# A change to a kernel

A Trainium2 kernel in Tile for eight cores. Each change is traced through the code before it is run; then its result is given, and at the end why.

## The inputs

From the reference program:

~~~python
D_MODEL = 1024
BATCH = 1
SEQ = 1024
DEPTH = 1
MIX_WIDTH = D_MODEL
DIFF_WIDTH = MIX_WIDTH // 2
RET_WIDTH = MIX_WIDTH - DIFF_WIDTH
N_DIFF_HEADS = 4
DIFF_V_DIM = DIFF_WIDTH // N_DIFF_HEADS
DIFF_QK_DIM = DIFF_V_DIM // 2
N_RET_HEADS = 4
RET_V_DIM = RET_WIDTH // N_RET_HEADS
RET_QK_DIM = RET_V_DIM // 2
DIFF_QK_COLS = N_DIFF_HEADS * 2 * DIFF_QK_DIM
RET_QK_COLS = N_RET_HEADS * RET_QK_DIM
SPLIT_SIZES = (DIFF_QK_COLS, DIFF_QK_COLS, DIFF_WIDTH, RET_QK_COLS, RET_QK_COLS, RET_WIDTH, RET_WIDTH)
SPLIT_POINTS = (512, 1024, 1536, 1792, 2048, 2560)
IN_COLS = 3072
ROPE_THETA = 500000.0
ROPE_FRACTION = 4
RET_THETA = 10000.0
Q_BLOCK = 128
RET_CHUNK = 128
N_KEYS = 128
N_EXPERTS = N_KEYS * N_KEYS
PEER_HEADS = 8
PEER_TOPK = 16
PEER_KEY_DIM = 256
PEER_TOKEN_BLOCK = 128
EPS = 1e-6
kernel_name = 'hybrid_diffattn_retnet_peer_encoder'
_drawn_inputs = setup_float32
def setup_float32(seed: int = 0) -> dict:
    key = jax.random.key(0)
    ks = jax.random.split(key, 16)
    f32 = jnp.float32
    nrm = jax.random.normal
    x = nrm(ks[0], (BATCH, SEQ, D_MODEL), f32)
    attn_norm_g = 1.0 + 0.02 * nrm(ks[1], (DEPTH, D_MODEL), f32)
    w_in = nrm(ks[2], (DEPTH, D_MODEL, IN_COLS), f32) * D_MODEL ** -0.5
    diff_lambda = 0.1 * nrm(ks[3], (DEPTH, 4, DIFF_QK_DIM), f32)
    diff_norm_g = 1.0 + 0.02 * nrm(ks[4], (DEPTH, DIFF_V_DIM), f32)
    gammas = 1.0 - jnp.exp2(-5.0 - jnp.arange(N_RET_HEADS, dtype=f32))
    base = jnp.log(-jnp.log(gammas))
    ret_log_decay = base[None, None, :] + 0.05 * nrm(ks[5], (DEPTH, 2, N_RET_HEADS), f32)
    ret_norm_g = 1.0 + 0.02 * nrm(ks[6], (DEPTH, N_RET_HEADS, RET_V_DIM), f32)
    w_out = nrm(ks[7], (DEPTH, MIX_WIDTH, D_MODEL), f32) * MIX_WIDTH ** -0.5
    ffn_norm_g = 1.0 + 0.02 * nrm(ks[8], (DEPTH, D_MODEL), f32)
    peer_w_query = nrm(ks[9], (DEPTH, D_MODEL, PEER_HEADS * PEER_KEY_DIM), f32) * D_MODEL ** -0.5
    peer_sub_keys = nrm(ks[10], (DEPTH, PEER_HEADS, 2, N_KEYS, PEER_KEY_DIM // 2), f32) * (PEER_KEY_DIM // 2) ** -0.5
    peer_u = nrm(ks[11], (DEPTH, N_EXPERTS, D_MODEL), f32) * D_MODEL ** -0.5
    peer_v = nrm(ks[12], (DEPTH, N_EXPERTS, D_MODEL), f32) * PEER_HEADS ** -0.5
    final_norm_g = 1.0 + 0.02 * nrm(ks[13], (D_MODEL,), f32)
    return {'x': x, 'attn_norm_g': attn_norm_g, 'w_in': w_in, 'diff_lambda': diff_lambda,
            'diff_norm_g': diff_norm_g, 'ret_log_decay': ret_log_decay, 'ret_norm_g': ret_norm_g,
            'w_out': w_out, 'ffn_norm_g': ffn_norm_g, 'peer_w_query': peer_w_query,
            'peer_sub_keys': peer_sub_keys, 'peer_u': peer_u, 'peer_v': peer_v,
            'final_norm_g': final_norm_g}
def setup_float32(seed=0):
    import zlib
    import numpy as np
    out = dict(_drawn_inputs(seed))
    spreads = {}
    factors = {'diff_lambda': 5.582,
     'diff_norm_g': 10.19,
     'ret_norm_g': 11.058,
     'ffn_norm_g': 7.558,
     'final_norm_g': 20.765}
    for name, (base, spread) in spreads.items():
        noise = np.random.default_rng([zlib.crc32(name.encode()), seed]).standard_normal(out[name].shape)
        drawn = base * np.exp(spread * noise) if base else spread * noise
        out[name] = __import__('jax').numpy.asarray(drawn.astype(out[name].dtype))
    for name, factor in factors.items():
        out[name] = (out[name] * factor).astype(out[name].dtype)
    return out
def setup_inputs():
    return {k: jnp.asarray(v).astype(jnp.bfloat16) for k, v in setup_float32(0).items()}
~~~

## The kernel

This version passes the check below. Parts that the changes do not touch are left out, as marked.

~~~python
import math
import ml_dtypes
import numpy as np
import concourse.bass as bass
from concourse import mybir
BF = mybir.dt.bfloat16
F32 = mybir.dt.float32
I32 = mybir.dt.int32
ALU = mybir.AluOpType
ACT = mybir.ActivationFunctionType
AX = mybir.AxisListType
RG = [list(range(8))]
PSUM = bass.MemoryType.PSUM
DRAM = bass.MemoryType.DRAM
EPS = 1e-6
PAIRS = [(a, b) for a in range(16) for b in range(16 // (a + 1))]
NPAIR = len(PAIRS)
ND = 6
TD = 16 * ND
NS = 128 - TD
NP = NS // 2
NXB = 5
def input_shard_spec():
    e = (None, ("core_a", "core_b", "hbm"), None)
    return {"x": e}
# ... lines 26 to 53 left out
def kernel(tc, ins, outs):
    nc = tc.nc
    out = outs[0]
    V, S, P, T, Y = nc.vector, nc.scalar, nc.gpsimd, nc.tensor, nc.sync
# ... lines 58 to 68 left out
    MAN = {mybir.EngineType.PE, mybir.EngineType.DVE, mybir.EngineType.Activation}
    def after(inst, prev):
        tc.add_manual_dep(
            inst.ins, prev.ins.name, mybir.DependencyInfo(mybir.DependencyClass.Sync, mybir.DependencyReason.DATA), reason="gate"
        )
    def send(name, dst, src, kind, pat, **kw):
        with tc.collective(replica_groups=RG, shared_outs=[dst], sems=1, stream=name) as cc:
            n = cc.remote_dma_broadcast_einops(dst, src, remote_sem=cc.sems[0], **{kind: pat}, **kw)
            cc.wait_inc(cc.sems[0], n, acquire=[dst])
    with (
        tc.tile_pool(name="keep", bufs=1) as keep,
        tc.tile_pool(name="dram", bufs=1, space=DRAM) as dram,
        tc.tile_pool(name="sm", bufs=2, space=PSUM) as psm,
    ):
        cs = keep.tile([128, 256], BF, name="cs")
        ident, perm = cs[:, 0:128], cs[:, 128:256]
        core = keep.tile([128, 8], F32, name="core")
        lnb = keep.tile([128, 1], F32, name="lnb")
        irow = keep.tile([128, 128 + NPAIR], I32, name="irow")
        row = keep.tile([128, 512], BF, name="row")
        bones = keep.tile([128, 128], F32, name="bones")
        gfs = keep.tile([128, 128], BF, name="gfs")
        utpool = tc.tile_pool(name="utpool", bufs=1, side="right")
        UT = utpool.__enter__().tile([128, 8, 2048], BF, name="UT")
        wq = [keep.tile([128, 8, 256], BF, name=f"wq{h}") for h in range(8)]
        skT = keep.tile([128, 16, 128], BF, name="skT")
        xown = keep.tile([128, 1024], BF, name="xown")
        xm = keep.tile([128, 1024], F32, name="xm")
        xnT = keep.tile([128, 8, 128], BF, name="xnT")
        st = keep.tile([128, 16], F32, name="st")
        V.memset(lnb[:], math.log(0.125))
        S.activation(st[:, 0:1], lnb[:], ACT.Exp)
        nh = keep.tile([128, 1], F32, name="nh")
        V.memset(nh[:], -0.5)
        def powr(y, v):
            P.tensor_tensor(y, v, nh[:], ALU.pow)
        def newton(y, v, n):
            t = keep.tile([128, n], F32, name=f"nt{n}")
            V.tensor_scalar(t[:].bitcast(I32), v.bitcast(I32), 1, None, ALU.logical_shift_right)
            V.tensor_scalar(y.bitcast(I32), t[:].bitcast(I32), -1.0, float(0x5F3759DF), ALU.mult, ALU.add)
            for _ in range(2):
                V.tensor_tensor(t[:], y, y, ALU.mult)
                V.scalar_tensor_tensor(t[:], t[:], -0.5, v, ALU.mult, ALU.mult)
                V.scalar_tensor_tensor(y, t[:], 1.5, y, ALU.add, ALU.mult)
        with (
            tc.tile_pool(name="big", bufs=3, space=PSUM) as pbig,
            tc.tile_pool(name="ph1", bufs=1) as p1,
            tc.tile_pool(name="ph1b", bufs=2) as p1b,
            tc.tile_pool(name="ustage", bufs=6) as ust,
        ):
            Y.dma_start(out=xown[:], in_=x[:, :])
            wqk = p1.tile([128, 8, 2, 128], BF, name="wqk")
            wv = p1.tile([128, 8, 320], BF, name="wv")
            def wload(dst, col, n):
                return Y.dma_start(out=dst, in_=w_in[:, bass.ds(col, n)].rearrange("(t p) c -> p t c", p=128))
            gat = p1.tile([128, 16], BF, name="gat")
# ... lines 125 to 130 left out
            cst = p1.tile([128, 2048], BF, name="cst")
# ... lines 132 to 134 left out
            ld = p1.tile([128, 8], BF, name="ld")
            lamp = p1.tile([128, 256], BF, name="lamp")
            Y.dma_start(out=ld[:], in_=ins["ret_log_decay"].rearrange("a d h -> a (d h)").partition_broadcast(128))
            Y.dma_start(out=lamp[:], in_=ins["diff_lambda"].rearrange("a d h -> a (d h)").partition_broadcast(128))
            with tc.manual_schedule(engines=MAN):
                gatf = p1.tile([128, 8], F32, name="gatf")
                V.tensor_copy(gatf[:], gat[:, 0:8])
                jk0 = p1b.tile([128, 512], BF, name="raw")
                jk1 = p1b.tile([128, 512], BF, name="u1")
# ... lines 144 to 147 left out
                h = p1.tile([128, 1024], BF, name="h")
                V.tensor_scalar(h[:], xown[:], st[:, 3:4], None, ALU.mult)
                ps = psm.tile([128, 8, 128], BF, name="sm")
                for k in range(8):
                    T.transpose(ps[:, k, :], h[:, k * 128 : (k + 1) * 128], ident)
                xT = p1.tile([128, 8, 128], BF, name="xT")
# ... lines 154 to 156 left out
                pw = pbig.tile([128, 1024], F32, name="big")
                for i in range(24):
                    T.matmul(pw[:, 0:512], lhsT=ident, rhs=cst[:, 0:512], start=True, stop=True)
                hT = keep.tile([128, 8, 8, 128], BF, name="hT", tag="xe")
                send("h", hT[:].rearrange("p r k t -> p r (k t)"), xT[:].rearrange("p k t -> p (k t)"), "repeat", "R p f -> S p R f")
                W = 1408
                ldf = p1.tile([128, 8], F32, name="ldf")
                S.activation(ldf[:], ld[:], ACT.Exp)
                tmp8 = p1.tile([128, 2, 4], F32, name="tmp8")
                V.tensor_tensor(tmp8[:], ldf[:].rearrange("p (d h) -> p d h", d=2), core[:, None, 0:4].to_broadcast([128, 2, 4]), ALU.mult)
                lgs = p1.tile([128, 2], F32, name="lgs")
                V.reduce_sum(lgs[:], tmp8[:], axis=AX.X)
                V.tensor_scalar(lgs[:, 0:1], lgs[:, 0:1], -1.0, None, ALU.mult)
                delta_t = p1b.tile([128, 2048], F32, name="pt")
                e1_t = p1b.tile([128, 2048], F32, name="pt")
# ... lines 172 to 176 left out
                D = p1.tile([128, W], BF, name="D")
                wgate = S.activation(D[:], e1, ACT.Exp, bias=lnb[:])
                lprod = p1.tile([128, 2, 64], F32, name="lprod")
                lv = lamp[:].rearrange("p (i j d) -> p i j d", i=2, j=2)
                V.tensor_tensor(lprod[:], lv[:, :, 0], lv[:, :, 1], ALU.mult)
                lam2 = p1.tile([128, 2], F32, name="lam2")
                V.reduce_sum(lam2[:], lprod[:], axis=AX.X)
                S.activation(lam2[:], lam2[:], ACT.Exp)
                nlam = p1.tile([128, 1], F32, name="nlam")
# ... lines 186 to 190 left out
            qd = p1.tile([65, 1024], BF, name="qd")
            kd = p1.tile([65, 1024], BF, name="kd")
            qr = p1.tile([128, 1024], BF, name="qr")
            kr = p1.tile([128, 1024], BF, name="kr")
            P.memset(kd[64:65, :], 1.0)
            VV = p1.tile([128, 8, 324], BF, name="VV")
            snd = p1.tile([128, 8, 320], BF, name="snd")
            P.memset(VV[:, :, 320:321], 1.0)
            nmx = p1.tile([128, 8], BF, name="nmx")
            th = p1.tile([128, 8, 64], BF, name="th")
            krh = p1.tile([128, 512], BF, name="krh")
            Vrh = p1.tile([128, 4, 128], BF, name="Vrh")
            rp = p1.tile([128, 4, 1024], BF, name="rp")
# ... lines 204 to 206 left out
            def proj(w, hf):
                if hf == 0:
                    bigw[w] = pbig.tile([128, 1024], F32, name="big")
# ... lines 210 to 212 left out
                raw = p1b.tile([128, 512], BF, name="raw")
                S.copy(raw[:], ps)
                sl = slice(hf * 512, hf * 512 + 512)
                u1 = p1b.tile([128, 512], BF, name="u1")
                u2 = p1b.tile([128, 512], BF, name="u2")
# ... lines 218 to 220 left out
            def rope(w, hf):
                u1, u2 = ub[w, hf]
                ps2 = psm.tile([128, 512], F32, name="sm")
                T.matmul(ps2[:], lhsT=ident, rhs=u1[:], start=True, stop=False)
                T.matmul(ps2[:], lhsT=perm, rhs=u2[:], start=False, stop=True)
                sl = slice(hf * 512, hf * 512 + 512)
                dd, rr = ((qd, qr), (kd, kr))[w]
                S.copy(dd[0:64, sl], ps2[0:64, :])
                S.copy(rr[64:128, sl], ps2[64:128, :])
            def vproj(t):
                ps = psm.tile([128, 320], F32, name="sm")
                for k in range(8):
                    T.matmul(ps[:], lhsT=hT[:, t, k, :], rhs=wv[:, k, :], start=k == 0, stop=k == 7)
                S.copy(VV[:, t, 0:320], ps[:])
            def rowmax(t):
                ps = pbig.tile([128, 1024], F32, name="big")
                for n in range(2):
                    T.matmul(ps[:, n * 512 : n * 512 + 512], lhsT=qd[0:64, t * 128 : (t + 1) * 128], rhs=kd[0:64, n * 512 : n * 512 + 512], start=True, stop=True)
                V.tensor_reduce(nmx[:, t : t + 1], ps[:], AX.X, ALU.max, negate=True)
            def maxrow(hf):
                psr = psm.tile([1, 512], F32, name="sm")
                for t in range(4):
                    T.matmul(psr[:, t * 128 : (t + 1) * 128], lhsT=nmx[:, hf * 4 + t : hf * 4 + t + 1], rhs=ident, start=True, stop=True)
                S.copy(qd[64:65, hf * 512 : hf * 512 + 512], psr[:])
            pts = []
            def probs(hf, kk):
                ps = pbig.tile([128, 1024], F32, name="big")
                for n in range(2):
                    kt = kk * 2 + n
                    T.matmul(ps[:, n * 512 : n * 512 + 512], lhsT=kd[:, kt * 128 : (kt + 1) * 128], rhs=qd[:, hf * 512 : hf * 512 + 512], start=True, stop=True)
                S.activation(pts[hf][:, 2 * kk : 2 * kk + 2].rearrange("p a b -> p (a b)"), ps[:], ACT.Exp, scale=0.125)
            def pv(hf, tp):
                ps = psm.tile([128, 2, 132], F32, name="sm")
                for i in range(2):
                    for kt in range(8):
                        T.matmul(ps[:, i, 0:129], lhsT=pts[hf][:, kt, (tp * 2 + i) * 128 : (tp * 2 + i + 1) * 128], rhs=VV[:, kt, 192:321], start=kt == 0, stop=kt == 7)
                rs = p1b.tile([128, 2], F32, name="rs")
                V.reciprocal(rs[:], ps[:, :, 128])
                q0 = hf * 4 + tp * 2
                V.tensor_tensor(snd[:, q0 : q0 + 2, 0:128], ps[:, :, 0:128], rs[:, :, None].to_broadcast([128, 2, 128]), ALU.mult)
            def rscore(kt):
                ps = pbig.tile([128, 1024], F32, name="big")
                for n in range(2):
                    T.matmul(ps[:, n * 512 : n * 512 + 512], lhsT=krh[64:128, kt * 128 : (kt + 1) * 128], rhs=qr[64:128, n * 512 : n * 512 + 512], start=True, stop=True)
                o = 384 - kt * 128
                V.tensor_tensor(rp[:, kt], ps[:], D[:, o : o + 1024], ALU.mult)
            def rpv(tq):
                ps = psm.tile([128, 4, 128], F32, name="sm")
                for i in range(4):
                    t = tq * 4 + i
                    for kt in range(4):
                        T.matmul(ps[:, i], lhsT=rp[:, kt, t * 128 : (t + 1) * 128], rhs=Vrh[:, kt], start=kt == 0, stop=kt == 3)
                S.copy(snd[:, tq * 4 : tq * 4 + 4, 128:256], ps[:])
            with tc.manual_schedule(engines=MAN):
# ... lines 275 to 284 left out
                for hf in range(2):
                    ptt = p1b.tile([128, 8, 512], BF, name="pt")
# ... lines 287 to 329 left out
            def gdma(out, in_):
                after(Y.dma_start(out=out, in_=in_), gate)
            for j in range(6):
                ut = ust.tile([128, 1024], BF, name="ut")
                gdma(ut[:], u_in[j * 128 : (j + 1) * 128, :])
                utiles.append(ut)
            wo = p1.tile([128, 8, 1024], BF, name="wo")
# ... lines 337 to 340 left out
            gffb = p1.tile([128, 1024], BF, name="gffb")
# ... lines 342 to 345 left out
            gsl = p1.tile([8, 256], BF, name="gsl")
# ... lines 347 to 350 left out
            sk = p1.tile([128, 16, 128], BF, name="sk", tag="wqk")
            gdma(sk[:], ins["peer_sub_keys"][0].rearrange("h p n d -> n (h p) d"))
            for j in range(6, 8):
                ut = ust.tile([128, 1024], BF, name="ut")
# ... lines 355 to 358 left out
            def utrans(js, eng):
                ps = pbig.tile([128, 2, 8, 128], BF, name="big")
                for i, j in enumerate(js):
                    for k in range(8):
                        T.transpose(ps[:, i, k], utiles[j][:, k * 128 : (k + 1) * 128], ident)
                    (S.copy if eng is S else V.tensor_copy)(UT[:, :, j * 128 : (j + 1) * 128], ps[:, i])
            rcv = p1.tile([128, 8, 320], BF, name="rcv")
            send("a", rcv[:], snd[:], "rearrange", "R p S f -> S p R f")
            gmf = p1.tile([128, 8], F32, name="gmf")
            rv4 = rcv[:].rearrange("p (h m) f -> p h m f", m=2)
            mixt = p1.tile([128, 2048], BF, name="mixt", tag="cst")
            mix = mixt[:, 0:1024].rearrange("p (k t) -> p k t", k=8)
            mixT = mixt[:, 1024:2048].rearrange("p (k t) -> p k t", k=8)
            av = p1.tile([128, 4, 128], F32, name="av")
            ro = p1.tile([128, 4, 128], F32, name="ro")
            rstat = p1.tile([128, 4, 2], F32, name="rstat")
            vv = p1.tile([128, 8], F32, name="vv")
            rr = p1.tile([128, 8], F32, name="rr")
            ssa = p1.tile([128, 4], F32, name="ssa")
            xn = p1.tile([128, 1024], BF, name="xn", tag="h")
            nh4 = nh[:].to_broadcast([128, 4])
            with tc.manual_schedule(engines=MAN):
                V.tensor_scalar(gmf[:, 0:4], gat[:, 8:9].to_broadcast([128, 4]), 1.0 - lam_init, None, ALU.mult)
                V.tensor_scalar(gmf[:, 4:8], gat[:, 12:16], 0.5, None, ALU.mult)
                psx = [pbig.tile([128, 512], F32, name=f"px{n}", tag="big") for n in range(2)]
                def warm(n):
                    for _ in range(n):
                        T.matmul(psx[0][:], lhsT=ident, rhs=wo[:, 0, 0:512], start=True, stop=True)
# ... lines 387 to 392 left out
                for i in range(2):
                    ptt = p1b.tile([128, 4, 1024], BF, name="pt")
# ... lines 395 to 397 left out
                bss = [p1b.tile([128, 6], F32, name=f"bs{hh}", bufs=1) for hh in range(4)]
# ... lines 399 to 402 left out
                for hh in range(4):
                    jk = p1b.tile([128, 512], BF, name="raw")
# ... lines 405 to 412 left out
                ps = psm.tile([128, 4, 128], BF, name="sm")
# ... lines 414 to 424 left out
                def skt(g):
                    ps = psm.tile([128, 8, 128], BF, name="sm")
                    for k in range(8):
                        T.transpose(ps[:, k], sk[:, g * 8 + k], ident)
                    S.copy(skT[:, g * 8 : g * 8 + 8], ps[:])
                def wout(n, k):
                    T.matmul(psx[n][:], lhsT=mixT[:, k], rhs=wo[:, k, n * 512 : n * 512 + 512], start=k == 0, stop=k == 7)
                ps = psm.tile([128, 4, 128], BF, name="sm")
# ... lines 433 to 439 left out
                for n in range(2):
# ... lines 441 to 443 left out
                    if n == 0:
                        jk = p1b.tile([128, 512], BF, name="raw")
                        S.activation(jk[:], xm[:, 0:512], ACT.Square, accum_out=st[:, 4:5])
                jk = p1b.tile([128, 512], BF, name="u1")
# ... lines 448 to 454 left out
                for n in range(2):
                    ps = psm.tile([128, 4, 128], BF, name="sm")
# ... lines 457 to 459 left out
            xef = keep.tile([128, 8, 8, 128], BF, name="xe", tag="xe")
            xe = xef[:].rearrange("p r k t -> p (r k t)")[:, 0 : 64 * TD].rearrange("p (r k t) -> p r k t", r=8, k=8)
            send("x", xe, xnT[:, :, NS:128], "repeat", "R p k t -> S p R k t")
            xnd = dram.tile([NS, 1024], BF, name="xnd")
            Y.dma_start(out=xnd[:], in_=xn[0:NS, :])
            with tc.manual_schedule(engines=MAN):
# ... lines 466 to 468 left out
                ps = psm.tile([128, 128], F32, name="sm")
                T.matmul(ps[:], lhsT=gsl[:, 0:128], rhs=gsl[:, 128:256], start=True, stop=True)
                S.copy(gfs[:], ps[:])
        with (
            tc.tile_pool(name="big2", bufs=2, space=PSUM, reuse_waits="tile") as pbig,
            tc.tile_pool(name="acc", bufs=1, space=PSUM, reuse_waits="tile") as pacc,
            tc.tile_pool(name="ph2", bufs=1, reuse_waits="tile") as p2,
            tc.manual_schedule(engines=MAN | {mybir.EngineType.Pool}),
        ):
            H = p2.tile([128, 16, 8, TD], BF, name="H")
            vsb = p2.tile([128, 16, 1024], BF, name="vsb")
            selT = p2.tile([128, 3, 128], BF, name="selT")
            eid = p2.tile([128, NS], I32, name="eid")
            dots = p2.tile([128, NS], F32, name="dots")
            wd = p2.tile([128, NS, NS], BF, name="wd")
            P.memset(wd[:], 0.0)
            vx = p2.tile([128, 2, 1024], BF, name="vx")
            gfb = p2.tile([NS, 1024], BF, name="gfb")
            Y.dma_start(out=gfb[:], in_=ins["final_norm_g"][None, :].partition_broadcast(NS))
            ugate = []
            def uphase(j, hooks=()):
                hooks = list(hooks)
                ps = pbig.tile([128, 2, 512], F32, name="big")
                for n in range(2):
                    for k in range(8):
                        if k == 4 and hooks:
                            hooks.pop(0)()
                        ugate.append(T.matmul(ps[:, n, 0 : 4 * TD], lhsT=UT[:, k, j * 128 : (j + 1) * 128], rhs=xe[:, n * 4 : n * 4 + 4, k, :], start=k == 0, stop=k == 7))
                    if hooks:
                        hooks.pop(0)()
                S.activation(H[:, j].rearrange("p (n r) t -> p n (r t)", n=2), ps[:, :, 0 : 4 * TD], ACT.Gelu)
            with (
                tc.tile_pool(name="pt1", bufs=1, reuse_waits="tile") as pt1,
                tc.tile_pool(name="pt2", bufs=2, reuse_waits="tile") as pt2,
            ):
                sE = pt1.tile([128, 16, 128], F32, name="sE")
                v16 = pt1.tile([128, 8, 2, 16], F32, name="v16")
                qss = {}
                def query(g):
                    ps = psm.tile([128, 4, 128], F32, name="sm")
                    for i in range(4):
                        hp = g * 4 + i
                        for k in range(8):
                            T.matmul(ps[:, i], lhsT=wq[hp // 2][:, k, hp % 2 * 128 : hp % 2 * 128 + 128], rhs=xnT[:, k], start=k == 0, stop=k == 7)
                    qss[g] = pt2.tile([128, 4, 128], BF, name="qs")
                    S.copy(qss[g][:], ps[:])
                def score(g):
                    ps = pbig.tile([128, 4, 128], F32, name="sc", tag="big")
                    for i in range(4):
                        T.matmul(ps[:, i], lhsT=qss[g][:, i], rhs=skT[:, g * 4 + i], start=True, stop=True)
                    V.scalar_tensor_tensor(
                        sE[:, g * 4 : g * 4 + 4].bitcast(I32), ps[:].bitcast(I32), -128, lane[:, None, :].to_broadcast([128, 4, 128]), ALU.bitwise_and, ALU.bitwise_or
                    )
                def top16(t):
                    sx = [pt2.tile([128, 128], F32, name=f"sx{p}") for p in range(2)]
                    for p in range(2):
                        V.max(v16[:, t, p, 0:8], sE[:, t * 2 + p])
                    for p in range(2):
                        V.match_replace(sx[p][:], v16[:, t, p, 0:8], sE[:, t * 2 + p], -3e38)
                    for p in range(2):
                        V.max(v16[:, t, p, 8:16], sx[p][:])
# ... lines 530 to 545 left out
                idx = pt1.tile([128, 8, 2, 16], I32, name="idx")
                V.tensor_scalar(idx[:], v16[:].bitcast(I32), 127, None, ALU.bitwise_and)
                ixd = [pt1.tile([128, 8, 16, 2], BF, name=f"ix{p}") for p in range(2)]
                cand = pt1.tile([128, 8, NPAIR], F32, name="cand")
# ... lines 550 to 561 left out
                g16 = pt1.tile([128, 8, 16], F32, name="g16")
                for t in range(0, 8, 2):
                    cx = [pt2.tile([128, NPAIR], F32, name=f"cx{i}") for i in range(2)]
# ... lines 565 to 570 left out
                sel = pt1.tile([128, 3, 8, 16], BF, name="sel")
                ge = pt1.tile([128, 8, 16], F32, name="ge")
                V.tensor_tensor(ge[:], g16[:], g16[:, :, 0:1].to_broadcast([128, 8, 16]), ALU.subtract)
                S.activation(ge[:], ge[:], ACT.Exp)
                for j in range(3, 7):
                    uphase(j)
                ab = pt1.tile([128, 2, 8, 16], I32, name="ab")
                V.tensor_scalar(ab[:, 0], g16[:].bitcast(I32), 0xF0, 4, ALU.bitwise_and, ALU.logical_shift_right)
                V.tensor_scalar(ab[:, 1], g16[:].bitcast(I32), 15, None, ALU.bitwise_and)
                abf = pt1.tile([128, 2, 8, 16], BF, name="abf")
# ... lines 581 to 584 left out
                oh2 = pt1.tile([128, 2, 8, 16, 16], BF, name="oh2", tag="sE")
# ... lines 586 to 592 left out
                gs = pt1.tile([128, 8], F32, name="gs")
# ... lines 594 to 603 left out
                ps = psm.tile([128, 3, 128], BF, name="sm")
                for a in range(3):
                    T.transpose(ps[:, a], sel[:, a].rearrange("p h k -> p (h k)"), ident)
                V.tensor_copy(selT[:], ps[:])
            v_in = ins["peer_v"][0][bass.ds(pid * 2048, 2048), :].rearrange("(j p) d -> p j d", p=128)
            xmd = dram.tile([TD, 1024], F32, name="xmd")
            after(Y.dma_start(out=xmd[:], in_=xm[NS:128, :]), ugate[0])
            for j in range(0, 16, 4):
                after(Y.dma_start(out=vsb[:, j : j + 4], in_=v_in[:, j : j + 4]), ugate[0])
            V.scalar_tensor_tensor(eid[:], selT[:, 0, 0:NS], 128.0, selT[:, 1, 0:NS], ALU.mult, ALU.add)
            rep2v = rep2.rearrange("p (a b) -> p a b", b=2)
            grs, gss, abt, ugs, vgs, xbs = {}, {}, {}, {}, {}, {}
            pgc = tc.tile_pool(name="pg", bufs=1, reuse_waits="tile")
            pg = pgc.__enter__()
            psS = pacc.tile([NS, 1024], F32, name="psS")
            v_all = ins["peer_v"][0]
            def xload(i):
                if i >= NP:
                    return
                xbs[i] = p2.tile([128, 2, 1024], BF, name="xb", bufs=NXB)
                Y.dma_start(out=xbs[i][:].rearrange("p a d -> p (a d)"), in_=xnd[2 * i : 2 * i + 2, :].rearrange("(o a) d -> o (a d)", o=1).partition_broadcast(128))
            def gather(i, dst, src):
                for u in range(2):
                    P.indirect_dma_start(
                        out=dst[:, u], out_offset=None, in_=src[:, :],
                        in_offset=bass.IndirectOffsetOnAxis(ap=eid[:, 2 * i + u : 2 * i + u + 1].bitcast(mybir.dt.uint32), axis=0),
                    )
            def gu(i):
                if i < NP:
                    ugs[i] = keep.tile([128, 2, 1024], BF, name=f"ug{i}", tag=f"wq{2 + i % 3}")
                    gather(i, ugs[i], u_all)
            def gv(i):
                if i < NP:
                    vgs[i] = vx if i % 4 == 3 else keep.tile([128, 2, 1024], BF, name=f"vg{i}", tag=f"wq{5 + i % 4}")
                    gather(i, vgs[i], v_all)
            def dot(i):
                if i >= NP:
                    return
                t = 2 * i
                ug, xb = ugs[i], xbs[i]
                V.tensor_tensor(ug[:, 1], ug[:, 1], xb[:, 1], ALU.mult)
                S.activation(ug[:, 1], ug[:, 1], ACT.Copy, accum_out=dots[:, t + 1 : t + 2])
                V.tensor_tensor_reduce(ug[:, 0], ug[:, 0], xb[:, 0], 1.0, 0.0, ALU.mult, ALU.add, dots[:, t : t + 1])
                S.activation(dots[:, t : t + 2], dots[:, t : t + 2], ACT.Gelu)
            def step(i):
                gu(i + 3)
                if 0 <= i < NP:
                    t = 2 * i
                    V.tensor_tensor(wd[:].rearrange("p a b -> p (a b)")[:, t * (NS + 1) : (t + 1) * (NS + 1) + 1 : NS + 1], dots[:, t : t + 2], selT[:, 2, t : t + 2], ALU.mult)
                dot(i + 1)
                xload(i + 1 + NXB)
                gv(i + 2)
                if 1 <= i <= NP:
                    for t in range(2 * i - 2, 2 * i):
                        for n in range(2):
                            T.matmul(psS[:, n * 512 : n * 512 + 512], lhsT=wd[:, t], rhs=vgs[i - 1][:, t % 2, n * 512 : n * 512 + 512], start=t == 0, stop=t == NS - 1)
            def sparse_out():
                z = xm[0:NS, :]
                V.tensor_tensor(z, psS[:], z, ALU.add)
                sf = pg.tile([NS, 4], F32, name="sfs")
                fo = pg.tile([NS, 1024], BF, name="fos", tag="A", bufs=2)
                S.activation(fo[:], z, ACT.Square, accum_out=sf[:, 0:1])
                V.tensor_scalar(sf[:, 1:2], sf[:, 0:1], 1.0 / 1024, EPS, ALU.mult, ALU.add)
                P.tensor_tensor(sf[:, 2:3], sf[:, 1:2], nh[0:NS, :], ALU.pow)
                V.scalar_tensor_tensor(fo[:], z, sf[:, 2:3], gfb[:], ALU.mult, ALU.mult)
                fa = keep.tile([NS, 8, 1024], BF, name="fas", tag="xe")
                send("f2", fa[:], fo[:], "repeat", "R p f -> S p R f")
                Y.dma_start(out=out[0].rearrange("(r a) d -> a r d", a=128)[0:NS], in_=fa[:])
            def onehot(c):
                if c >= ND:
                    return
                A = pg.tile([128, 8, 128, 2], BF, name="A", bufs=2)
                B = pg.tile([128, 8, 128, 2], BF, name="B", bufs=2)
                rb = rep2v[:, None].to_broadcast([128, 8, 128, 2])
                def tokb(src):
                    return src.rearrange("p (t u) -> p t u", u=2)[:, :, None, :].to_broadcast([128, 8, 128, 2])
                tok = slice(NS + c * 16, NS + c * 16 + 16)
                V.tensor_tensor(A[:], rb, tokb(selT[:, 0, tok]), ALU.is_equal)
                V.tensor_tensor(B[:], rb, tokb(selT[:, 1, tok]), ALU.is_equal)
                V.tensor_tensor(B[:], B[:], tokb(selT[:, 2, tok]), ALU.mult)
                abt[c] = (A, B)
            def gates(c):
                if c >= ND:
                    return []
                A, B = abt[c]
                Gs = gss[c] = pg.tile([128, 128, 16], BF, name="Gs", bufs=2)
                def group(q):
                    ps = psm.tile([128, 4, 128], F32, name="sm")
                    for i in range(4):
                        t = q * 4 + i
                        T.matmul(ps[:, i], lhsT=B[:, t // 2, :, t % 2], rhs=A[:, t // 2, :, t % 2], start=True, stop=True)
                    S.copy(Gs[:, :, q * 4 : q * 4 + 4].rearrange("p i t -> p t i"), ps[:])
                return [lambda q=q: group(q) for q in range(4)]
            def gsend(c):
                if c >= ND:
                    return
                Gs = gss[c]
                grs[c] = keep.tile([128, 8, 256], BF, name=f"Gr{c}", tag=f"wq{c % 2}")
                send(f"g{c % 2}", grs[c][:], Gs[:].rearrange("p (s i) t -> p s (i t)", s=8), "rearrange", "R p S f -> S p R f")
            for i in range(NXB):
                xload(i)
            gu(0)
            gv(0)
            gu(1)
            onehot(0)
            uphase(7)
            step(-1)
            uphase(8, gates(0))
            step(0)
            onehot(1)
            uphase(9)
            step(1)
            gsend(0)
            uphase(10, gates(1))
            step(2)
            uphase(11)
            step(3)
            onehot(2)
            gsend(1)
            uphase(12)
# ... lines 724 to 726 left out
            uphase(14)
            step(6)
            uphase(15)
            utpool.__exit__(None, None, None)
            p3c = tc.tile_pool(name="ph3", bufs=1, side="right", reuse_waits="tile")
            p3bc = tc.tile_pool(name="ph3b", bufs=2, side="right", reuse_waits="tile")
            p3, p3b = p3c.__enter__(), p3bc.__enter__()
            xms = p3.tile([128, ND, 128], F32, name="xms")
            Y.dma_start(out=xms[:], in_=xmd[:].rearrange("(c t) (g n) -> (t g) c n", c=ND, g=8))
            yrs, ghs, ccs, psts = {}, {}, {}, {}
            def gh(c):
                if c >= ND:
                    return
                ghs[c] = p3b.tile([128, 16, 8, 16], BF, name="GH")
                g = grs[c][:].rearrange("p r (j t) -> p j r t", t=16)
                for js in (slice(0, 12), slice(12, 16)) if c == 0 else (slice(0, 16),):
                    V.tensor_tensor(ghs[c][:, js], g[:, js], H[:, js, :, c * 16 : c * 16 + 16], ALU.mult)
            def post_a(c):
                z = p3b.tile([128, 128], F32, name="z")
                sf = p3b.tile([128, 4], F32, name="sf")
                ccs[c].wait_inc(ccs[c].sems[1], nc.gpsimd.remote_dma_broadcast_local_sem_inc, acquire=[yrs[c][:]], block_collective=True)
                V.tensor_tensor(z[:], yrs[c][:], xms[:, c], ALU.add)
                jk = p3b.tile([128, 128], BF, name="jkz")
                S.activation(jk[:], z[:], ACT.Square, accum_out=sf[:, 0:1])
                return z, sf
            def post_b(c, z, sf):
                ps = psm.tile([128, 4], F32, name="sm")
                T.matmul(ps[:, 0:1], lhsT=bones[:], rhs=sf[:, 0:1], start=True, stop=True)
                V.tensor_scalar(sf[:, 1:2], ps[:, 0:1], 1.0 / 1024, EPS, ALU.mult, ALU.add)
                powr(sf[:, 2:3], sf[:, 1:2])
                fo = p3b.tile([128, 128], BF, name="fo")
                V.scalar_tensor_tensor(fo[:], z[:], sf[:, 2:3], gfs[:], ALU.mult, ALU.mult)
                fa = p3b.tile([128, 8, 128], BF, name="fa")
                send(f"f{c % 2}", fa[:], fo[:], "repeat", "R p f -> S p R f")
                Y.dma_start(out=out[0].rearrange("(r c t) (g n) -> c t g r n", c=8, t=16, g=8)[NS // 16 + c].rearrange("t g r n -> (t g) r n"), in_=fa[:])
            def vphase(c, hooks):
                ps = pbig.tile([128, 1024], F32, name="big")
                for n in range(2):
                    for j in range(16):
                        if hooks.get((n, j)):
                            hooks[n, j]()
                        if c > 1 and n == 0 and j == 14:
                            post_b(c - 2, *psts[c - 2])
                        T.matmul(ps[:, n * 512 : n * 512 + 512], lhsT=ghs[c][:, j].rearrange("p r t -> p (r t)"), rhs=vsb[:, j, n * 512 : n * 512 + 512], start=j == 0, stop=j == 15)
                if c:
                    psts[c - 1] = post_a(c - 1)
                yp = p3b.tile([128, 1024], BF, name="yp")
                S.copy(yp[:, 0:512], ps[:, 0:512])
                (V.tensor_copy if c == ND - 1 else S.copy)(yp[:, 512:1024], ps[:, 512:1024])
                yrs[c] = p3b.tile([128, 128], BF, name="yr")
                with tc.collective(replica_groups=RG, shared_outs=[yrs[c][:]], shared_ins=[yp[:]], sems=2, stream=f"y{c % 2}") as cc:
                    n = cc.remote_dma_broadcast_einops(
                        yrs[c][:], yp[:], remote_sem=cc.sems[0], local_sem=cc.sems[1], reduce="R (S p) (g n) -> S (p g) n", op=ALU.add, sizes={"S": 8, "g": 8, "p": 16}
                    )
                    cc.wait_inc(cc.sems[0], n, acquire_for_writing=[yp[:]])
                ccs[c] = cc
            def inner(c):
                s0 = 8 + 2 * c
                gt = gates(c + 2)
                def first():
                    gt[0]() if gt else None
                    gh(c + 1)
                def sent():
                    gt[3]() if gt else None
                    gsend(c + 2)
                def second():
                    step(s0)
                    onehot(c + 3)
                def third():
                    step(s0 + 1)
                def fourth():
                    if s0 == NP:
                        sparse_out()
                return {
                    (0, 1): first, (0, 4): gt[1] if gt else None, (0, 7): gt[2] if gt else None, (0, 10): sent,
                    (0, 12): second, (1, 2): third, (1, 13): fourth}
            gh(0)
            step(7)
            for c in range(ND):
                vphase(c, inner(c))
            post_b(ND - 2, *psts[ND - 2])
            post_b(ND - 1, *post_a(ND - 1))
# ... lines 809 to 812 left out
~~~

## The check

Each version is built for the chip and then run in the instruction-level simulator with its race detector on. The run must end, and the outputs must be finite and agree with the reference within bounds. A version can fail by a data race, a semaphore race, a deadlock, NaN or inf, wrong values, a read of memory that it has not written, or a refusal by the build. The simulator fills memory that was never written with NaN and refuses most reads of bytes that still belong to an earlier tile. Tile gives a tile its slot at its first write; tiles of one tag take their slots in the order in which the code first writes them, while other ready work may be reordered; a deadlock over slots is found when the kernel is built. The race detector takes semaphore waits and drains, with what follows from them, as order. Queue order serves between TensorE's matmuls and transposes, except in the row-tile case below; on another engine it does not order a compute instruction's write after an earlier compute instruction's read, whatever the distance. It also counts as data races, when nothing orders them, two engines on one PSUM bank and 32-partition quadrant, reads included; two matmuls from different row tiles of one tiling mode into one bank and quadrant; and two Pool instructions in which different Q7 cores both read or both write the same 16 partitions, the cores being counted from each operand's start partition. A wait on an engine's compute instruction covers its earlier compute instructions. Most reads of SBUF or PSUM bytes last written under another tensor's name are refused, padding included.

## Change 1, to the kernel above

~~~diff
--- before.py
+++ after.py
@@ -15,11 +15,14 @@
 EPS = 1e-6
 PAIRS = [(a, b) for a in range(16) for b in range(16 // (a + 1))]
 NPAIR = len(PAIRS)
-ND = 6
+NCH = 8
+ND = 5
 TD = 16 * ND
-NS = 128 - TD
-NP = NS // 2
-NXB = 5
+NT = 128 - TD
+NP = NT // 2
+NXB = 8
+NUG = 5
+STEPS = ((8, 9, 10), (11, 12, 13), (14, 15, 16), (17, 18, 19), (20, 21, 22), (23,), (), ())
 def input_shard_spec():
     e = (None, ("core_a", "core_b", "hbm"), None)
     return {"x": e}
@@ -459,9 +462,9 @@
                     (S.copy if n == 0 else V.tensor_copy)(xnT[:, n * 4 : n * 4 + 4], ps[:])
             xef = keep.tile([128, 8, 8, 128], BF, name="xe", tag="xe")
             xe = xef[:].rearrange("p r k t -> p (r k t)")[:, 0 : 64 * TD].rearrange("p (r k t) -> p r k t", r=8, k=8)
-            send("x", xe, xnT[:, :, NS:128], "repeat", "R p k t -> S p R k t")
-            xnd = dram.tile([NS, 1024], BF, name="xnd")
-            Y.dma_start(out=xnd[:], in_=xn[0:NS, :])
+            send("x", xe, xnT[:, :, 0:TD], "repeat", "R p k t -> S p R k t")
+            xnd = dram.tile([NT, 1024], BF, name="xnd")
+            Y.dma_start(out=xnd[:], in_=xn[TD:128, :])
             with tc.manual_schedule(engines=MAN):
                 skt(1)
                 for j in range(13, 16):
@@ -470,21 +473,16 @@
                 T.matmul(ps[:], lhsT=gsl[:, 0:128], rhs=gsl[:, 128:256], start=True, stop=True)
                 S.copy(gfs[:], ps[:])
         with (
-            tc.tile_pool(name="big2", bufs=2, space=PSUM, reuse_waits="tile") as pbig,
-            tc.tile_pool(name="acc", bufs=1, space=PSUM, reuse_waits="tile") as pacc,
+            tc.tile_pool(name="big2", bufs=3, space=PSUM, reuse_waits="tile") as pbig,
             tc.tile_pool(name="ph2", bufs=1, reuse_waits="tile") as p2,
             tc.manual_schedule(engines=MAN | {mybir.EngineType.Pool}),
         ):
             H = p2.tile([128, 16, 8, TD], BF, name="H")
             vsb = p2.tile([128, 16, 1024], BF, name="vsb")
             selT = p2.tile([128, 3, 128], BF, name="selT")
-            eid = p2.tile([128, NS], I32, name="eid")
-            dots = p2.tile([128, NS], F32, name="dots")
-            wd = p2.tile([128, NS, NS], BF, name="wd")
-            P.memset(wd[:], 0.0)
-            vx = p2.tile([128, 2, 1024], BF, name="vx")
-            gfb = p2.tile([NS, 1024], BF, name="gfb")
-            Y.dma_start(out=gfb[:], in_=ins["final_norm_g"][None, :].partition_broadcast(NS))
+            eid = p2.tile([128, NT], I32, name="eid")
+            dots = p2.tile([128, NT], F32, name="dots")
+            gw = p2.tile([128, NT], BF, name="gw")
             ugate = []
             def uphase(j, hooks=()):
                 hooks = list(hooks)
@@ -572,7 +570,7 @@
                 ge = pt1.tile([128, 8, 16], F32, name="ge")
                 V.tensor_tensor(ge[:], g16[:], g16[:, :, 0:1].to_broadcast([128, 8, 16]), ALU.subtract)
                 S.activation(ge[:], ge[:], ACT.Exp)
-                for j in range(3, 7):
+                for j in range(3, 8):
                     uphase(j)
                 ab = pt1.tile([128, 2, 8, 16], I32, name="ab")
                 V.tensor_scalar(ab[:, 0], g16[:].bitcast(I32), 0xF0, 4, ALU.bitwise_and, ALU.logical_shift_right)
@@ -606,17 +604,15 @@
                     T.transpose(ps[:, a], sel[:, a].rearrange("p h k -> p (h k)"), ident)
                 V.tensor_copy(selT[:], ps[:])
             v_in = ins["peer_v"][0][bass.ds(pid * 2048, 2048), :].rearrange("(j p) d -> p j d", p=128)
-            xmd = dram.tile([TD, 1024], F32, name="xmd")
-            after(Y.dma_start(out=xmd[:], in_=xm[NS:128, :]), ugate[0])
+            xmd = dram.tile([128, 1024], F32, name="xmd")
+            after(Y.dma_start(out=xmd[:], in_=xm[:]), ugate[0])
             for j in range(0, 16, 4):
                 after(Y.dma_start(out=vsb[:, j : j + 4], in_=v_in[:, j : j + 4]), ugate[0])
-            V.scalar_tensor_tensor(eid[:], selT[:, 0, 0:NS], 128.0, selT[:, 1, 0:NS], ALU.mult, ALU.add)
+            V.scalar_tensor_tensor(eid[:], selT[:, 0, TD:128], 128.0, selT[:, 1, TD:128], ALU.mult, ALU.add)
             rep2v = rep2.rearrange("p (a b) -> p a b", b=2)
-            grs, gss, abt, ugs, vgs, xbs = {}, {}, {}, {}, {}, {}
+            grs, gss, abt, ugs, xbs = {}, {}, {}, {}, {}
             pgc = tc.tile_pool(name="pg", bufs=1, reuse_waits="tile")
             pg = pgc.__enter__()
-            psS = pacc.tile([NS, 1024], F32, name="psS")
-            v_all = ins["peer_v"][0]
             def xload(i):
                 if i >= NP:
                     return
@@ -630,12 +626,8 @@
                     )
             def gu(i):
                 if i < NP:
-                    ugs[i] = keep.tile([128, 2, 1024], BF, name=f"ug{i}", tag=f"wq{2 + i % 3}")
+                    ugs[i] = keep.tile([128, 2, 1024], BF, name=f"ug{i}", tag=f"wq{3 + i % NUG}")
                     gather(i, ugs[i], u_all)
-            def gv(i):
-                if i < NP:
-                    vgs[i] = vx if i % 4 == 3 else keep.tile([128, 2, 1024], BF, name=f"vg{i}", tag=f"wq{5 + i % 4}")
-                    gather(i, vgs[i], v_all)
             def dot(i):
                 if i >= NP:
                     return
@@ -646,44 +638,27 @@
                 V.tensor_tensor_reduce(ug[:, 0], ug[:, 0], xb[:, 0], 1.0, 0.0, ALU.mult, ALU.add, dots[:, t : t + 1])
                 S.activation(dots[:, t : t + 2], dots[:, t : t + 2], ACT.Gelu)
             def step(i):
-                gu(i + 3)
+                gu(i + NUG - 1)
                 if 0 <= i < NP:
                     t = 2 * i
-                    V.tensor_tensor(wd[:].rearrange("p a b -> p (a b)")[:, t * (NS + 1) : (t + 1) * (NS + 1) + 1 : NS + 1], dots[:, t : t + 2], selT[:, 2, t : t + 2], ALU.mult)
+                    V.tensor_tensor(gw[:, t : t + 2], dots[:, t : t + 2], selT[:, 2, TD + t : TD + t + 2], ALU.mult)
                 dot(i + 1)
                 xload(i + 1 + NXB)
-                gv(i + 2)
-                if 1 <= i <= NP:
-                    for t in range(2 * i - 2, 2 * i):
-                        for n in range(2):
-                            T.matmul(psS[:, n * 512 : n * 512 + 512], lhsT=wd[:, t], rhs=vgs[i - 1][:, t % 2, n * 512 : n * 512 + 512], start=t == 0, stop=t == NS - 1)
-            def sparse_out():
-                z = xm[0:NS, :]
-                V.tensor_tensor(z, psS[:], z, ALU.add)
-                sf = pg.tile([NS, 4], F32, name="sfs")
-                fo = pg.tile([NS, 1024], BF, name="fos", tag="A", bufs=2)
-                S.activation(fo[:], z, ACT.Square, accum_out=sf[:, 0:1])
-                V.tensor_scalar(sf[:, 1:2], sf[:, 0:1], 1.0 / 1024, EPS, ALU.mult, ALU.add)
-                P.tensor_tensor(sf[:, 2:3], sf[:, 1:2], nh[0:NS, :], ALU.pow)
-                V.scalar_tensor_tensor(fo[:], z, sf[:, 2:3], gfb[:], ALU.mult, ALU.mult)
-                fa = keep.tile([NS, 8, 1024], BF, name="fas", tag="xe")
-                send("f2", fa[:], fo[:], "repeat", "R p f -> S p R f")
-                Y.dma_start(out=out[0].rearrange("(r a) d -> a r d", a=128)[0:NS], in_=fa[:])
             def onehot(c):
-                if c >= ND:
+                if c >= NCH:
                     return
                 A = pg.tile([128, 8, 128, 2], BF, name="A", bufs=2)
                 B = pg.tile([128, 8, 128, 2], BF, name="B", bufs=2)
                 rb = rep2v[:, None].to_broadcast([128, 8, 128, 2])
                 def tokb(src):
                     return src.rearrange("p (t u) -> p t u", u=2)[:, :, None, :].to_broadcast([128, 8, 128, 2])
-                tok = slice(NS + c * 16, NS + c * 16 + 16)
+                tok = slice(c * 16, c * 16 + 16)
                 V.tensor_tensor(A[:], rb, tokb(selT[:, 0, tok]), ALU.is_equal)
                 V.tensor_tensor(B[:], rb, tokb(selT[:, 1, tok]), ALU.is_equal)
-                V.tensor_tensor(B[:], B[:], tokb(selT[:, 2, tok]), ALU.mult)
+                V.tensor_tensor(B[:], B[:], tokb(selT[:, 2, tok] if c < ND else gw[:, c * 16 - TD : c * 16 - TD + 16]), ALU.mult)
                 abt[c] = (A, B)
             def gates(c):
-                if c >= ND:
+                if c >= NCH:
                     return []
                 A, B = abt[c]
                 Gs = gss[c] = pg.tile([128, 128, 16], BF, name="Gs", bufs=2)
@@ -695,50 +670,52 @@
                     S.copy(Gs[:, :, q * 4 : q * 4 + 4].rearrange("p i t -> p t i"), ps[:])
                 return [lambda q=q: group(q) for q in range(4)]
             def gsend(c):
-                if c >= ND:
+                if c >= NCH:
                     return
                 Gs = gss[c]
-                grs[c] = keep.tile([128, 8, 256], BF, name=f"Gr{c}", tag=f"wq{c % 2}")
+                grs[c] = keep.tile([128, 8, 256], BF, name=f"Gr{c}", tag=f"wq{c % 3}")
                 send(f"g{c % 2}", grs[c][:], Gs[:].rearrange("p (s i) t -> p s (i t)", s=8), "rearrange", "R p S f -> S p R f")
             for i in range(NXB):
                 xload(i)
-            gu(0)
-            gv(0)
-            gu(1)
+            for i in range(NUG - 1):
+                gu(i)
             onehot(0)
-            uphase(7)
+            uphase(8)
             step(-1)
-            uphase(8, gates(0))
+            uphase(9, gates(0))
             step(0)
             onehot(1)
-            uphase(9)
+            uphase(10)
             step(1)
             gsend(0)
-            uphase(10, gates(1))
             step(2)
-            uphase(11)
+            uphase(11, gates(1))
             step(3)
+            uphase(12)
             onehot(2)
             gsend(1)
-            uphase(12)
             step(4)
             uphase(13)
             step(5)
+            step(6)
             uphase(14)
-            step(6)
+            step(7)
             uphase(15)
             utpool.__exit__(None, None, None)
             p3c = tc.tile_pool(name="ph3", bufs=1, side="right", reuse_waits="tile")
             p3bc = tc.tile_pool(name="ph3b", bufs=2, side="right", reuse_waits="tile")
             p3, p3b = p3c.__enter__(), p3bc.__enter__()
-            xms = p3.tile([128, ND, 128], F32, name="xms")
-            Y.dma_start(out=xms[:], in_=xmd[:].rearrange("(c t) (g n) -> (t g) c n", c=ND, g=8))
+            xms = p3.tile([128, NCH, 128], F32, name="xms")
+            Y.dma_start(out=xms[:], in_=xmd[:].rearrange("(c t) (g n) -> (t g) c n", c=NCH, g=8))
             yrs, ghs, ccs, psts = {}, {}, {}, {}
             def gh(c):
-                if c >= ND:
+                if c >= NCH:
                     return
                 ghs[c] = p3b.tile([128, 16, 8, 16], BF, name="GH")
                 g = grs[c][:].rearrange("p r (j t) -> p j r t", t=16)
+                if c >= ND:
+                    V.tensor_copy(ghs[c][:], g)
+                    return
                 for js in (slice(0, 12), slice(12, 16)) if c == 0 else (slice(0, 16),):
                     V.tensor_tensor(ghs[c][:, js], g[:, js], H[:, js, :, c * 16 : c * 16 + 16], ALU.mult)
             def post_a(c):
@@ -758,7 +735,7 @@
                 V.scalar_tensor_tensor(fo[:], z[:], sf[:, 2:3], gfs[:], ALU.mult, ALU.mult)
                 fa = p3b.tile([128, 8, 128], BF, name="fa")
                 send(f"f{c % 2}", fa[:], fo[:], "repeat", "R p f -> S p R f")
-                Y.dma_start(out=out[0].rearrange("(r c t) (g n) -> c t g r n", c=8, t=16, g=8)[NS // 16 + c].rearrange("t g r n -> (t g) r n"), in_=fa[:])
+                Y.dma_start(out=out[0].rearrange("(r c t) (g n) -> c t g r n", c=8, t=16, g=8)[c].rearrange("t g r n -> (t g) r n"), in_=fa[:])
             def vphase(c, hooks):
                 ps = pbig.tile([128, 1024], F32, name="big")
                 for n in range(2):
@@ -772,7 +749,7 @@
                     psts[c - 1] = post_a(c - 1)
                 yp = p3b.tile([128, 1024], BF, name="yp")
                 S.copy(yp[:, 0:512], ps[:, 0:512])
-                (V.tensor_copy if c == ND - 1 else S.copy)(yp[:, 512:1024], ps[:, 512:1024])
+                (V.tensor_copy if c == NCH - 1 else S.copy)(yp[:, 512:1024], ps[:, 512:1024])
                 yrs[c] = p3b.tile([128, 128], BF, name="yr")
                 with tc.collective(replica_groups=RG, shared_outs=[yrs[c][:]], shared_ins=[yp[:]], sems=2, stream=f"y{c % 2}") as cc:
                     n = cc.remote_dma_broadcast_einops(
@@ -781,31 +758,35 @@
                     cc.wait_inc(cc.sems[0], n, acquire_for_writing=[yp[:]])
                 ccs[c] = cc
             def inner(c):
-                s0 = 8 + 2 * c
-                gt = gates(c + 2)
-                def first():
-                    gt[0]() if gt else None
-                    gh(c + 1)
-                def sent():
-                    gt[3]() if gt else None
-                    gsend(c + 2)
-                def second():
-                    step(s0)
-                    onehot(c + 3)
-                def third():
-                    step(s0 + 1)
-                def fourth():
-                    if s0 == NP:
-                        sparse_out()
-                return {
-                    (0, 1): first, (0, 4): gt[1] if gt else None, (0, 7): gt[2] if gt else None, (0, 10): sent,
-                    (0, 12): second, (1, 2): third, (1, 13): fourth}
+                last = c == NCH - 3
+                gt = gates(c + 2) if not last else []
+                h = {}
+                spots = [(0, 1), (0, 4), (0, 7), (0, 10), (0, 13), (1, 2), (1, 6), (1, 10)]
+                acts = [[] for _ in spots]
+                acts[0].append(lambda: gh(c + 1))
+                for q, g in enumerate(gt):
+                    acts[q].append(g)
+                if not last:
+                    acts[3].append(lambda: gsend(c + 2))
+                for q, i in enumerate(STEPS[c]):
+                    acts[((3, 5, 7) if not last else (0, 1, 2))[q]].append(lambda i=i: step(i))
+                if c + 3 < NCH - 1:
+                    acts[4].append(lambda: onehot(c + 3))
+                if last:
+                    late = []
+                    def begin():
+                        onehot(c + 2)
+                        late.extend(gates(c + 2))
+                    acts[0].append(begin)
+                    for q in range(4):
+                        acts[4 + q].append(lambda q=q: late[q]())
+                    acts[7].append(lambda: gsend(c + 2))
+                return {p: (lambda a=a: [f() for f in a]) for p, a in zip(spots, acts)}
             gh(0)
-            step(7)
-            for c in range(ND):
+            for c in range(NCH):
                 vphase(c, inner(c))
-            post_b(ND - 2, *psts[ND - 2])
-            post_b(ND - 1, *post_a(ND - 1))
+            post_b(NCH - 2, *psts[NCH - 2])
+            post_b(NCH - 1, *post_a(NCH - 1))
             p3bc.__exit__(None, None, None)
             p3c.__exit__(None, None, None)
             pgc.__exit__(None, None, None)
~~~

### Trace

1. Hunks in order.
 - Constants: `NCH = 8`, `ND = 5`, so `TD` = 80, `NT` = 48, `NP` = 24; `NXB = 8`, `NUG = 5`, `STEPS`.
 - `send("x")` takes `xnT[:, :, 0:TD]`; `xnd` takes rows 80 to 127.
 - PSUM: `big2` goes to 3 buffers and `acc` goes. `wd`, `vx`, `gfb`, `psS` go; `gw` is new.
 - `uphase(7)` moves into the earlier loop; `xmd` holds all 128 rows; `eid` reads `TD:128`.
 - `ug` tags are `wq{3 + i % NUG}`, `Gr` tags are `wq{c % 3}`. `gv`, `sparse_out` and the "f2" stream go.
 - Chunks 5 to 7 take weights from `gw`, and `gh` copies for them.
 - `inner` is rewritten; the tail runs to `NCH`.

2. PSUM. `sm` holds 2 buffers of one bank. `big` is `[128, 2, 512]` F32, two banks, times 3 is 6. The sum is 8 of 8, and each two-bank tile takes matmuls of 512 columns at most; `uphase` writes 4·80 = 320 columns into each half.

3. SBUF. p2 before: H 24576, vsb 32768, selT 768, eid and dots 256, wd 2048, vx 4096, gfb 2048, xb 20480: 87040 bytes. After: H 20480, vsb 32768, selT 768, eid and dots 384, gw 96, xb 32768: 87264. Keep is about 64.7 KB of bytes (wq 32768, hT 16384, skT 4096, xm 4096, xown, xnT 2048 each, row 1024, irow about 736, cs, bones 512 each, gfs 256, small ones). With UT 32768 and pg 24576 (A, B, Gs at 4096, two each) the sum is near 209312 of about 212,800. About 3.5 KB is left as far as the printed tiles show. On the right, `xms` grows to 4096 and ph3b is about 19 KB, both within UT's 32768.

4. Do the token ranges agree? Dense tokens are 0 to 79: `xe` from `xnT[:, :, 0:TD]`, and H is indexed `c * 16 : c * 16 + 16` with c up to 4, ending at 80. Sparse tokens are 80 to 127: `eid` from `selT[:, 0, TD:128]`, `xnd` from `xn[TD:128]`, and the gate from `selT[:, 2, TD + t : TD + t + 2]`. One mapping throughout.

5. The gather loop, first trips. The start issues `gu(0)` to `gu(3)`. `step(-1)` then calls `gu(-1 + 5 - 1)`, which is `gu(3)` again. Does the double gather break anything? Both take tag wq6. The first ug3 has two writes and no reader; its release follows its accessors, so the second ug3 waits for those DMAs and rewrites the whole slot. `ugs[3]` names the second, which `dot(3)` reads. The Pool queue waits only on DMAs already issued. Wasted work, right bytes.

6. Middle trip, `step(10)`: `gu(14)` takes wq{3+4} = wq7, whose holder ug9 was last read by `dot(9)` in `step(8)`. `gw[:, 20:22]` reads dots written by `dot(10)` in `step(9)`. `dot(11)` reads ug11, issued in `step(7)`. `xload(19)` takes slot 19 % 8 = 3, last held by xb11, just read by `dot(11)`. Every wait points backward in program order.

7. Last trips. `step(22)` runs `dot(23)`; `step(23)` writes `gw[:, 46:48]` and its `dot(24)` returns. The prologue runs -1 to 7, and `STEPS` gives 8 to 23 once each. All 48 columns of dots and gw are written.

8. Is gw written before each one-hot reads it? `onehot(5)` runs in vphase 2 at (0, 13) and needs steps 0 to 7: prologue. `onehot(6)` runs in vphase 3 and needs steps 8 to 15, done by vphase 2. `onehot(7)` sits in `begin` of vphase 5. There `acts[0]` holds `gh(6)`, then `step(23)`, then `begin`, because the STEPS loop appends before the `if last:` block. So columns 32 to 47 are complete.

9. Dictionary reads at call time: `inner(0)` calls `gates(2)` with `abt[2]` from the prologue; `inner(4)` calls `gates(6)`, from vphase 3; `inner(5)` defers `gates(7)`; `inner(6)` gets an empty list. `late[0]` to `late[3]` run at acts 4 to 7 after `begin` at act 0, and `gsend(7)` follows `late[3]` in act 7. `gh(7)` comes in vphase 6. The one-hot for 7 takes the A and B slots of chunk 5, whose matmuls ran in vphase 3. Gs for 7 follows `gsend(5)`.

10. Values of chunks 5 to 7. `B` is weighted by gelu(dot)·gate, the group matmul puts sel1 on partitions and sel0 on the free axis, and the split by 16 sends core and j. `V.tensor_copy(ghs[c][:], g)` has shape [128, 16, 8, 16] on both sides, SBUF to SBUF. vsb holds row j·128 + p, so the v product is the sparse sum, merged across cores by the same ADD. The residual comes from `xms[:, c]` for all 8 chunks, and `xm` is no longer overwritten. The output index `[c]` covers rows 0 to 127 per core.

11. Removed `sparse_out`: it wrote rows 0 to 31 per core of the output and read `psS` and `gfb`. Chunks 0 to 7 now write every row, and `gfs` norms all of them.

12. Cross-core buffers. Gr3 takes wq0 after `gh(0)`; Gr5 takes wq2 after `gh(2)` in vphase 1; Gr7 takes wq1 after `gh(4)` in vphase 3. All are free well before their `gsend`. Streams stay `g{c % 2}`. Could increments of send 2 meet the wait of send 0? With two tags the slot release of Gr0 lay between them; now Gr2's slot is wq2, free since the queries. The separation rests on how a stream orders its collectives: each `send` carries its own `cc.wait_inc(cc.sems[0], n, acquire=[dst])` under one stream name. The Trainium skill does not say how streams act, so this remains the least covered point. The y and f streams keep two buffers to two streams.

13. PE order in vphase: group matmuls reuse `sm` after an earlier `S.copy` or, for the slot that `post_b` used, after its `V.tensor_scalar`; ACT's dot work waits on DVE and gathers issued earlier. The skill's PSUM page counts any two engines on one bank and quadrant as a collision; each `big` and `sm` tile is its own bank set, and reads follow the stopping matmul through the tile's dependence. The added `big` buffer only delays reuse. Omitted lines (such as 530 to 545) may name `NS`; nothing printed does so after the change.

14. Weighing. Indices, slots and first writes close. The riskiest new access is `onehot(7)`'s read of `gw[:, 32:48]`, closed by the order of appends in `acts[0]`. A remaining doubt is the three Gr slots under two streams, where a semaphore race is possible but no printed line shows one. The repeated `gu(3)` costs time only. The version is expected to pass.

Verdict before the run: it passes the check (chance of passing: 77 in 100).

### Result

The version passed the check.

## Why change 1 passed

A near version read memory that it had not written, or went out of bounds:

~~~text
concourse.bass_interp.WorkerFailure: Worker process crashed during simulation: 2 (exit code 1), 5 (exit code 1), 7 (exit code 1), 8 (exit code 1)
Worker 2 raised RuntimeError: Attempt to read data for sbuf tensor gw_1027 (id: 119) accessed memory that's potentially conflicting with
- wo_650 (line 339, id: 84)
(The other workers' errors are in this exception's `raised`, and on stderr.)
~~~

From that version to this one:

~~~diff
--- before.py
+++ after.py
@@ -23,5 +23,5 @@
 NXB = 8
 NUG = 5
-STEPS = ((8, 9, 10), (11, 12, 13), (14, 15, 16, 17), (18, 19, 20), (21, 22, 23), (), (), ())
+STEPS = ((8, 9, 10), (11, 12, 13), (14, 15, 16), (17, 18, 19), (20, 21, 22), (23,), (), ())
 def input_shard_spec():
     e = (None, ("core_a", "core_b", "hbm"), None)
@@ -759,22 +759,28 @@
                 ccs[c] = cc
             def inner(c):
-                gt = gates(c + 2)
-                steps = list(STEPS[c])
-                def nxt():
-                    if steps:
-                        step(steps.pop(0))
-                def first():
-                    gt[0]() if gt else None
-                    gh(c + 1)
-                def sent():
-                    gt[3]() if gt else None
-                    gsend(c + 2)
-                    nxt()
-                def second():
-                    onehot(c + 3)
-                return {
-                    (0, 1): first, (0, 4): gt[1] if gt else None, (0, 7): gt[2] if gt else None, (0, 10): sent,
-                    (0, 12): second, (1, 2): nxt, (1, 6): nxt, (1, 10): nxt,
-                }
+                last = c == NCH - 3
+                gt = gates(c + 2) if not last else []
+                h = {}
+                spots = [(0, 1), (0, 4), (0, 7), (0, 10), (0, 13), (1, 2), (1, 6), (1, 10)]
+                acts = [[] for _ in spots]
+                acts[0].append(lambda: gh(c + 1))
+                for q, g in enumerate(gt):
+                    acts[q].append(g)
+                if not last:
+                    acts[3].append(lambda: gsend(c + 2))
+                for q, i in enumerate(STEPS[c]):
+                    acts[((3, 5, 7) if not last else (0, 1, 2))[q]].append(lambda i=i: step(i))
+                if c + 3 < NCH - 1:
+                    acts[4].append(lambda: onehot(c + 3))
+                if last:
+                    late = []
+                    def begin():
+                        onehot(c + 2)
+                        late.extend(gates(c + 2))
+                    acts[0].append(begin)
+                    for q in range(4):
+                        acts[4 + q].append(lambda q=q: late[q]())
+                    acts[7].append(lambda: gsend(c + 2))
+                return {p: (lambda a=a: [f() for f in a]) for p, a in zip(spots, acts)}
             gh(0)
             for c in range(NCH):
~~~

It could most easily have broken at `onehot(7)`, which reads `gw[:, c * 16 - TD : c * 16 - TD + 16]`, that is columns 32 to 47. `step(i)` writes columns 2i and 2i+1, so steps 16 to 23 must come first in program order; a dependence can only point to a write already issued.

In the near version, vphase 4 held steps 21, 22 and 23. `sent` at (0, 10) ran step 21, then `second` at (0, 12) ran `onehot(7)`; steps 22 and 23 followed at (1, 2) and (1, 6). Columns 44 to 47 were still unwritten under the name gw. The message fits: the read of `gw_1027` met bytes of `wo_650`, a tile of the closed `ph1` pool. It does not name the reading instruction, but only `onehot` reads gw, and the columns of chunks 5 and 6 were written before their one-hots, which leaves `onehot(7)`.

Here `if c + 3 < NCH - 1` keeps `onehot(7)` out of vphase 4. In vphase 5 `acts[0]` receives `gh(6)`, then `step(23)` from `STEPS[5] = (23,)`, then `begin`, which calls `onehot(c + 2)`. Steps 20 to 22 ran in vphase 4. Chunks 5 and 6 need steps 0 to 7 and 8 to 15, done by the prologue and by vphase 2.

The deciding rule, that most reads of a tile's bytes before a write under its name are refused, comes from the check and the message; the order comes from the code.

On a chip. No chip run of this version is shown, and a pass in the simulator leaves that open.

The trace in hindsight. The forecast was right. Step 8 decided it: it set each one-hot against the steps that fill its columns and found the append order in `acts[0]`, exactly what the near version lacked; step 14 names the same access as the riskiest. Steps 7 and 9 support it with complete step coverage and `late` filled before use. The byte sums of step 3, the slots of steps 5 and 6 and the Gr tags of step 12 recount correctly. The doubt in step 12 about two g streams over three slots, left to unknown stream behaviour, is settled for the simulator by the pass, as is the space estimate for the build. Step 13 rested on left-out lines for any further use of `NS`.

To carry over. Where a loop fills a tile column by column and a later stage reads a block of it, list for each block the last step that fills it and check that this step is issued before the read, the last block above all.
